# A change to a kernel

A Trainium2 kernel in Tile. Each change is traced through the code before it is run; then its result is given, and at the end why.

## The inputs

From the reference program:

~~~python
D_MODEL = 1024
BATCH = 1
SEQ = 256
DEPTH = 2
HEAD_DIM = 64
GROUP_WIDTH = D_MODEL // 2
GROUP_HEADS = GROUP_WIDTH // HEAD_DIM
RW_HEADS = GROUP_HEADS
RW_DIM = GROUP_WIDTH
DECAY_LORA = 64
AAA_LORA = 64
GATE_LORA = 128
RW_GN_EPS = 64e-5
MLA_HEADS = GROUP_HEADS
MLA_NOPE = HEAD_DIM
MLA_ROPE = HEAD_DIM // 2
MLA_V = HEAD_DIM
MLA_Q_RANK = D_MODEL // 4
MLA_KV_RANK = D_MODEL // 8
FOX_HEADS = GROUP_HEADS
FOX_DIM = GROUP_WIDTH
MOBA_HEADS = GROUP_HEADS
MOBA_DIM = GROUP_WIDTH
MOBA_BLOCK = 256
MOBA_TOPK = 3
MOBA_Q_CHUNK = 32
Q_BLOCK = 128
ROPE_THETA = 10000.0
NORM_EPS = 1e-6
D_FF = 256 * ((8 * D_MODEL // 3 + 255) // 256)
N_EXPERTS = 8
TOP_K = 2
D_EXPERT = 7 * D_MODEL // 2
RW_SIZES = (RW_DIM, RW_DIM, RW_DIM, DECAY_LORA, AAA_LORA, GATE_LORA)
RW_COLS = sum(RW_SIZES)
MLA_SIZES = (MLA_Q_RANK, MLA_KV_RANK, MLA_ROPE)
IN0_COLS = RW_COLS + sum(MLA_SIZES)
FOX_SIZES = (FOX_DIM, FOX_DIM, FOX_DIM, FOX_HEADS)
FOX_COLS = sum(FOX_SIZES)
def setup_inputs(seed: int = 0) -> dict:
    key = jax.random.key(seed)
    ks = iter(jax.random.split(key, 40))
    D = D_MODEL
    def nrm(shape, scale):
        return scale * jax.random.normal(next(ks), shape, jnp.float32)
    def gain(n):
        return 1.0 + nrm((n,), 0.05)
    return {
        'x': nrm((BATCH, SEQ, D), 1.0),
        'norm_mix_0': gain(D),
        'w_in_0': nrm((D, IN0_COLS), D ** -0.5),
        'shift_mu_0': jax.random.uniform(next(ks), (RW_COLS,), jnp.float32, 0.2, 0.8),
        'rw_w0_0': jax.random.uniform(next(ks), (RW_DIM,), jnp.float32, -6.0, -1.0),
        'rw_w2_0': nrm((DECAY_LORA, RW_DIM), DECAY_LORA ** -0.5),
        'rw_a0_0': nrm((RW_DIM,), 0.1),
        'rw_a2_0': nrm((AAA_LORA, RW_DIM), AAA_LORA ** -0.5),
        'rw_g2_0': nrm((GATE_LORA, RW_DIM), GATE_LORA ** -0.5),
        'rw_kk_0': 0.85 + nrm((RW_DIM,), 0.05),
        'rw_ka_0': 1.0 + nrm((RW_DIM,), 0.05),
        'rw_rk_0': nrm((RW_HEADS, HEAD_DIM), 0.1),
        'rw_lnx_g_0': gain(RW_DIM),
        'rw_lnx_b_0': nrm((RW_DIM,), 0.02),
        'mla_qnorm_0': gain(MLA_Q_RANK),
        'mla_wuq_0': nrm((MLA_Q_RANK, MLA_HEADS * (MLA_NOPE + MLA_ROPE)), MLA_Q_RANK ** -0.5),
        'mla_kvnorm_0': gain(MLA_KV_RANK),
        'mla_wukv_0': nrm((MLA_KV_RANK, MLA_HEADS * (MLA_NOPE + MLA_V)), MLA_KV_RANK ** -0.5),
        'w_out_0': nrm((MIX0_OUT, D), MIX0_OUT ** -0.5),
        'norm_ffn_0': gain(D),
        'ffn_wg_0': nrm((D, D_FF), D ** -0.5),
        'ffn_wu_0': nrm((D, D_FF), D ** -0.5),
        'ffn_wd_0': nrm((D_FF, D), D_FF ** -0.5),
        'norm_mix_1': gain(D),
        'w_in_1': nrm((D, IN1_COLS), D ** -0.5),
        'fox_bf_1': 3.0 + nrm((FOX_HEADS,), 0.5),
        'w_out_1': nrm((MIX1_OUT, D), MIX1_OUT ** -0.5),
        'norm_ffn_1': gain(D),
        'router_1': nrm((D, N_EXPERTS), D ** -0.5),
        'moe_wg_1': nrm((N_EXPERTS, D, D_EXPERT), D ** -0.5),
        'moe_wu_1': nrm((N_EXPERTS, D, D_EXPERT), D ** -0.5),
        'moe_wd_1': nrm((N_EXPERTS, D_EXPERT, D), D_EXPERT ** -0.5),
        'final_norm': gain(D),
    }
def setup_inputs(seed=0):
    import zlib
    import numpy as np
    out = dict(_drawn_inputs(seed))
    spreads = {}
    factors = {'rw_lnx_b_0': 4.024, 'mla_qnorm_0': 3.06}
    for name, (base, spread) in spreads.items():
        noise = np.random.default_rng([zlib.crc32(name.encode()), seed]).standard_normal(out[name].shape)
        drawn = base * np.exp(spread * noise) if base else spread * noise
        out[name] = __import__('jax').numpy.asarray(drawn.astype(out[name].dtype))
    for name, factor in factors.items():
        out[name] = (out[name] * factor).astype(out[name].dtype)
    return out
~~~

## The kernel

This version passes the check below. Parts that the changes do not touch are left out, as marked.

~~~python
import math
from contextlib import ExitStack, contextmanager
import numpy as np
import concourse.bass as bass
import concourse.tile as tile
from concourse import mybir
from concourse.bass import ds
F32 = mybir.dt.float32
F32R = mybir.dt.float32r
BF = mybir.dt.bfloat16
I32 = mybir.dt.int32
I16 = mybir.dt.int16
# ... lines 13 to 23 left out
DE = 3584
NFC = DE // 512
# ... lines 26 to 36 left out
def _consts():
# ... lines 38 to 40 left out
    same = p[:, None] // 64 == p[None, :] // 64
# ... lines 42 to 64 left out
    k = {"fold": np.concatenate([np.eye(64), np.eye(64)]).astype(f),
         "place": np.broadcast_to(np.array(PLACE, f), (128, 8)).copy(),
         "number": np.broadcast_to(e.astype(f), (128, 8)).copy()}
    return c, d, k, np.concatenate(msk, 1)
_CST, _CSL, _CSK, _MSK = _consts()
# ... lines 70 to 78 left out
_VOFF = {}
# ... lines 80 to 84 left out
def build(tc, I, out, dbg=None, upto=99):
    with ExitStack() as es:
        _build(tc, tc.nc, es, I, out, dbg or {}, upto)
def _build(tc, nc, es, I, out, dbg, upto):
    const = es.enter_context(tc.tile_pool(name="const", bufs=1))
# ... lines 90 to 94 left out
    def right(stack, name, bufs):
        return stack.enter_context(tc.tile_pool(name=name, bufs=bufs, side="right", reuse_waits="tile"))
# ... lines 97 to 106 left out
    def ps(shape, name, tag="ps"):
        return banks[tag].tile(shape, F32, name=name, tag=tag)
    @contextmanager
    def in_order(start=None):
        traced = nc.cur_bb.bb.instructions
        start = len(traced) if start is None else start
# ... lines 113 to 123 left out
    def load_pieces(src, n, piece, mid=None):
        raws = []
        for j in range(0, n, piece):
# ... lines 127 to 129 left out
            raws.append(raw[:, :w])
            if len(raws) == 2 and mid is not None:
# ... lines 132 to 138 left out
    def split_raw(raw):
# ... lines 140 to 142 left out
        split_to(hi[:, :w], lo[:, :w], raw)
        return hi[:, :w], lo[:, :w]
    def split_to(hi, lo, src):
        nc.scalar.copy(out=hi, in_=src)
        nc.vector.tensor_tensor(out=lo, in0=src, in1=hi.bitcast(F32), op=OP.subtract)
    def mm3(o, a, b, start, stop):
        nc.tensor.matmul(o, lhsT=a[0], rhs=b[0], start=start, stop=False)
        nc.tensor.matmul(o, lhsT=a[1], rhs=b[0], start=False, stop=False)
        nc.tensor.matmul(o, lhsT=a[0], rhs=b[1], start=False, stop=stop)
# ... lines 152 to 154 left out
    ident = const.tile([128, 128], F32, name="ident")
    csk = const.tile([128, NCSK], F32, name="csk")
    before = ExitStack()
# ... lines 158 to 161 left out
    def gain(k, n=D, t=None, o=0, eng=None):
        g = t if t is not None else b4([128, D], "gain")
# ... lines 164 to 178 left out
    def preload(func, after=None):
        after = eps if after is None else after.bitcast(F32)
        nc.scalar.activation(dummy, after, func, bias=eps, scale=0.0)
# ... lines 182 to 187 left out
    def late_consts(pool):
# ... lines 189 to 193 left out
        nc.gpsimd.tensor_copy(identb, ident)
# ... lines 195 to 198 left out
    class Blocks:
        def __init__(self, n, name, alloc):
            self.t = [(alloc([128, 4, S], name + "h", F32R), alloc([128, 4, S], name + "l", F32R))
                      for _ in range(-(-n // 4))]
# ... lines 203 to 210 left out
    half = (slice(0, 512), slice(512, 1024))
    def rsqrt(y, x, t):
        nc.vector.tensor_scalar(t.bitcast(I32), x.bitcast(I32), 1, None, op0=OP.logical_shift_right)
        nc.vector.tensor_scalar(y.bitcast(I32), t.bitcast(I32), -1.0, float(0x5F3759DF), op0=OP.mult, op1=OP.add)
        for _ in range(3):
# ... lines 216 to 218 left out
    def rstd(tb, junk, mid=None):
        ss = small.tile([128, 2], F32, name="ss", bufs=4)
        for q in range(2):
            o = junk[:, half[q % (junk.shape[-1] // 512)]]
            nc.scalar.activation(o, h[:, tb, half[q]], AF.Square, accum_out=ss[:, q:q + 1])
        if mid is not None:
# ... lines 225 to 228 left out
        if mid is None:
            nc.vector.reciprocal(rs, rs)
        return rs
    class Norm:
# ... lines 233 to 237 left out
        def scale(self, tb, q):
            c = half[q]
            nc.vector.scalar_tensor_tensor(self.t[tb][:, c], h[:, tb, c], self.rs, self.g[:, c],
                                           op0=OP.mult, op1=OP.mult)
        def transpose(self, tb, q, tag="ps"):
            pt = ps([128, 4, 128], "pt", tag)
            for k in range(4):
                kb = 4 * q + k
                nc.tensor.transpose(pt[:, k, :], self.t[tb][:, kb * 128:(kb + 1) * 128], ident)
            return pt
        def block(self, tb, q, tag="ps"):
            hi, lo = self.u.four(q, tok(tb))
            split_to(hi, lo, self.transpose(tb, q, tag))
    class First:
# ... lines 252 to 254 left out
        def split(self, i):
# ... lines 256 to 258 left out
            nc.scalar.copy(out=hi, in_=raw)
# ... lines 260 to 262 left out
        def run(self, N, sink, tag="ps", at=2):
            acc = [ps([128, self.n], "tp", tag) for _ in range(2)]
            for j, (i, tb) in enumerate(((0, 0), (1, 0), (2, 0), (0, 1), (1, 1), (2, 1), (3, 0), (3, 1))):
                if j == at:
                    for q in range(2):
                        N.block(1, q)
                if i not in self.w:
                    self.split(i)
                tok_step(acc, N.u, self.w[i], self.n, i, tb)
                if i == 3:
                    sink(tb, acc[tb])
    def ring_gain(k):
        return gain(k, t=wraw.tile([128, D], F32, name="raw", tag="raw"))
    def norm_tiles(stack, t=None):
        up = right(stack, "u", 4)
        if t is None:
            tp = right(stack, "un", 2)
            t = [tp.tile([128, D], F32, name="un") for _ in range(2)]
# ... lines 281 to 293 left out
    def last_down(dp, hook, N, first, ptag):
        hook.append(lambda: first and N.block(0, 0, ptag))
        for step in dp:
            if step == "tail":
# ... lines 298 to 300 left out
            if step == "first":
                break
# ... lines 303 to 308 left out
        run(dp)
# ... lines 310 to 317 left out
    def attention(att, qT, kT, vtok, scale, res, tags):
# ... lines 319 to 321 left out
        y = [b4([128, NH, 64], "yt") for _ in range(2)]
        for hh in range(NH):
# ... lines 324 to 334 left out
            nc.vector.tensor_reduce(mx[:, 0:1], sc[:, 0:128], axis=AX.X, op=OP.max)
            nc.vector.tensor_reduce(mx[:, 1:2], sc[:, 128:384], axis=AX.X, op=OP.max)
# ... lines 337 to 345 left out
            for b in range(3):
                nc.tensor.transpose(pt[:, b * 128:(b + 1) * 128], P[:, b * 128:(b + 1) * 128], ident)
            PT = att.tile([128, 384], F32, name="PTs")
            if j % 2:
                nc.scalar.copy(out=PT, in_=pt)
# ... lines 351 to 364 left out
        for tb in range(2):
            pt = ps([128, 4, 128], "pt", tP)
            yf = y[tb].rearrange("p h v -> p (h v)")
            for k in range(4):
                nc.tensor.transpose(pt[:, k, :], yf[:, k * 128:(k + 1) * 128], ident)
            hi, lo = y_.four(0, tok(tb))
            split_to(hi, lo, pt)
            yield
        res.append(y_)
    def down_proj(src, nk, y, func=None, tag="acc", hook=(), ahead=0):
# ... lines 375 to 380 left out
        acc = [[ps([128, 512], "acc", tag) for _ in range(2)] for _ in range(2)]
        steps = [(k, tb) for k in range(nk - tail) for tb in range(2)]
        steps += [(k, tb) for tb in range(2) for k in range(nk - tail, nk)]
        for k, tb in steps:
# ... lines 385 to 387 left out
            if k == nk - tail and tb == 0 and func is not None:
                preload(func, y(nk - 1)[0][:, 0:1])
            for q in range(2):
                c = half[q]
                mm3(acc[tb][q], a, (w[k][0][:, c], w[k][1][:, c]), k == 0, k == nk - 1)
# ... lines 393 to 400 left out
    def tok_step(acc, u, w, n, i, tb):
        for k in range(2):
            kb = 2 * i + k
            c = slice(k * n, (k + 1) * n)
            mm3(acc[tb], u(kb, tok(tb)), (w[0][:, c], w[1][:, c]), kb == 0, kb == 7)
    due = []
    def tok_proj(src, n, u, sink, tag="ps"):
        sp = stream(src, 8 * n, piece=2 * n)
        acc = [ps([128, n], "tp", tag) for _ in range(2)]
        w = {}
        for i, tb in ((0, 0), (1, 0), (0, 1), (1, 1), (2, 0), (2, 1), (3, 0), (3, 1)):
# ... lines 412 to 420 left out
    def col_proj(src, nb, m, u, sink):
        sp = stream(src, nb * 8 * m, piece=8 * m)
        for j in range(nb):
            wh, wl = sp(j)
            a = ps([m, S], "cp")
            for kb in range(8):
                s = slice(kb * m, (kb + 1) * m)
                mm3(a, (wh[:, s], wl[:, s]), u(kb), kb == 0, kb == 7)
            sink(j, a)
            yield
    def run(*gens):
        gens = list(gens)
        while gens:
            for g in list(gens):
                if next(g, "end") == "end":
                    gens.remove(g)
    def first_steps(gen, n):
        for _ in range(n):
            next(gen)
            yield
    def spread(gen, every, fill):
        for n, _ in enumerate(gen):
            if n % every == every - 1:
                next(fill, None)
        run(fill)
    def chain(*gens):
        for g in gens:
            yield from g
    def rope(alloc, dst, src, tab, d, tb, nh):
        co = tab[:, tb, None, 0:d].to_broadcast([128, nh, d])
        a, b = (alloc("rope", nh * d).rearrange("p (h d) -> p h d", d=d) for _ in range(2))
        hd = d // 2
        nc.vector.tensor_tensor(out=a, in0=src, in1=co, op=OP.mult)
        nc.vector.tensor_tensor(out=b[:, :, 0:hd], in0=src[:, :, hd:d],
                                in1=tab[:, tb, None, d:d + hd].to_broadcast([128, nh, hd]), op=OP.mult)
        nc.vector.tensor_tensor(out=b[:, :, hd:d], in0=src[:, :, 0:hd],
                                in1=tab[:, tb, None, d + hd:2 * d].to_broadcast([128, nh, hd]), op=OP.mult)
        nc.vector.tensor_tensor(out=dst, in0=a, in1=b, op=OP.add)
    with ExitStack() as l0:
        set_banks(l0, ps=4, pp0=2, pp1=2)
# ... lines 461 to 473 left out
        nc.sync.dma_start(ident, I["ident"])
# ... lines 475 to 477 left out
        N = Norm(g0, [b4([128, D], "un") for _ in range(2)], b4)
# ... lines 479 to 490 left out
        mo = _VOFF["mu"][0]
        nc.vector.tensor_scalar(omu, vec[:, mo:mo + 14], -1.0, 1.0, op0=OP.mult, op1=OP.add)
# ... lines 493 to 506 left out
        sg, aa, gg, Pt, iP, kn, bb, k2, sq = ({} for _ in range(9))
# ... lines 508 to 535 left out
        def decay(b):
            L = b1("L")
# ... lines 538 to 544 left out
        def keys(bs):
            a = ps([128, 2, 2, 2], "nn")
            for i, b in enumerate(bs):
# ... lines 548 to 556 left out
            for tb in range(2):
                nc.tensor.transpose(t[:, tok(tb)], rn[:, tb].rearrange("p a b -> p (a b)"), ident)
            rT = b1("rT")
            nc.scalar.copy(out=rT[0:4], in_=t)
            yield
            for i, b in enumerate(bs):
# ... lines 563 to 573 left out
        Y, bonus, mv = {}, {}, {}
# ... lines 575 to 580 left out
        def pair(p):
# ... lines 582 to 587 left out
            bd = [blockdiag("bdx", bufs=6)[:, 0] for _ in range(3)]
# ... lines 589 to 594 left out
            for s in halves:
                nc.scalar.copy(out=bV[s, :, s], in_=c4(v[s]))
                for w in range(2):
                    nc.scalar.copy(out=bCR[s, w, :, s], in_=KR[s, :, w, :])
            G = [rt.tile([128, 2, 4, 128], F32, name=f"G{w}") for w in range(2)]
            for w, lh in enumerate((bB, bK)):
# ... lines 601 to 611 left out
            nc.gpsimd.tensor_copy(U, ident[:, None, :].to_broadcast([128, 4, 128]))
# ... lines 613 to 620 left out
            X = rt.tile([128, 4, 128], F32, name="X")
            nc.gpsimd.memset(X, 0.0)
# ... lines 623 to 626 left out
            for w, lh in enumerate((bB, bK, bV)):
                g = ps([128, 4, 128], "tk", pp)
                for c in range(4):
                    nc.tensor.transpose(g[:, c, :], lh[:, c, :], ident)
                if w < 2:
                    nc.scalar.copy(out=tk[w], in_=g)
                else:
                    for s in halves:
                        nc.scalar.copy(out=vs[s], in_=g[s, :, s])
            yield
            for lv in range(1, 6):
# ... lines 638 to 641 left out
                g = ps([128, 4, 128], "X", pp)
                for c in range(4):
                    nc.tensor.matmul(g[:, c, :], lhsT=An[:, c, :], rhs=T[:, c, :], start=True, stop=True)
                nc.scalar.copy(out=part(X, lv, 0), in_=part(g, lv, 0))
                yield
                g = ps([128, 4, 128], "dU", pp)
                for c in range(4):
                    nc.tensor.matmul(g[:, c, :], lhsT=X[:, c, :], rhs=U[:, c, :], start=True, stop=True)
# ... lines 650 to 658 left out
            Y[p] = b1("Y")
            mv[p] = rt.tile([128, 4, 2], F32, name="mv")
            Sp = None
            for c in range(4):
# ... lines 663 to 667 left out
                nc.scalar.copy(out=W, in_=w_)
# ... lines 669 to 686 left out
                y_ = ps([128, 64], "Y", pp)
# ... lines 688 to 691 left out
                nc.scalar.copy(out=c4(Y[p])[:, c, :], in_=y_)
                bn = rt.tile([128, 6], F32, name="bn")
                nc.vector.bn_stats(bn, c4(Y[p])[:, c, :])
# ... lines 695 to 699 left out
        def finish(p, table=False):
            if not ya:
                ya.append(Blocks(4, "ya", b4))
            Yc = c4(Y[p])
# ... lines 704 to 718 left out
            for c in range(4):
                nc.tensor.transpose(g[:, c, :], bd[:, c, :], ident)
# ... lines 721 to 727 left out
            split_to(hi, lo, y_)
# ... lines 729 to 733 left out
        def lat_sink(tb, acc):
# ... lines 735 to 743 left out
            nc.scalar.copy(out=kr[:, tb, :], in_=acc[:, 384:416])
        def lat_T():
            for tb in range(2):
                pt = ps([128, 3, 128], "pt")
                for k in range(3):
                    nc.tensor.transpose(pt[:, k, :], lat[tb][:, k * 128:(k + 1) * 128], ident)
                split_to(lat_[0][:, :, tok(tb)], lat_[1][:, :, tok(tb)], pt)
                yield
        def mla():
# ... lines 753 to 756 left out
            def heads_T(w, src):
                for g in range(2):
                    t = qkT[w, g] = b4([128, 4, S], "qkT")
                    for hp in range(2):
                        pt = ps([96, 2, 2, 128], "qkT")
                        for hh in range(2):
                            for tb in range(2):
                                nc.tensor.transpose(pt[:, hh, tb, :], src[tb][:, 4 * g + 2 * hp + hh, :], ident)
                        (nc.scalar.copy if hp % 2 else nc.vector.tensor_copy)(
# ... lines 766 to 769 left out
            q_ = [b4([128, NH, 96], "qtok") for _ in range(2)]
            for tb in range(2):
                qf = q_[tb].rearrange("p h d -> p (h d)")
                for o, n in ((0, 512), (512, 256)):
                    a = ps([128, n], "mq")
                    for k in range(2):
                        mm3(a, lt(k, tb), (uq[k][0][:, o:o + n], uq[k][1][:, o:o + n]), k == 0, k == 1)
                    nc.scalar.copy(out=qf[:, o:o + n], in_=a)
                rope(b1, q_[tb][:, :, 64:96], q_[tb][:, :, 64:96], tab, 32, tb, NH)
                yield
            yield from heads_T(0, q_)
            ukh, ukl = stream(I["mla_w"][:, 1536:2560], 1024)(0)
            k_ = [b4([128, NH, 96], "ktok") for _ in range(2)]
            vt = b4([128, 2, NH, 64], "vtok")
            for tb in range(2):
                for g in range(2):
                    a = ps([128, 4, 128], "mk")
                    s = slice(g * 512, (g + 1) * 512)
                    mm3(a.rearrange("p h d -> p (h d)"), lt(2, tb), (ukh[:, s], ukl[:, s]), True, True)
                    nc.scalar.copy(out=k_[tb][:, 4 * g:4 * g + 4, 0:64], in_=a[:, :, 0:64])
# ... lines 790 to 794 left out
            yield from heads_T(1, k_)
            yield from attention(att, lambda hh, tb: qkT[0, hh // 4][0:96, hh % 4, tok(tb)],
# ... lines 797 to 800 left out
        with in_order(mark):
            first.run(N, lat_sink, at=3)
        late_consts(rt)
        proj = col_proj(w0s[:, 0:14336], 14, 128, u, rw_sink)
        for _ in range(4):
            next(proj)
        gates()
        next(proj)
# ... lines 809 to 811 left out
        for _ in range(3):
            next(proj)
            next(ky)
        def more():
            next(proj)
            yield
            next(proj)
# ... lines 819 to 822 left out
            for _ in range(3):
                next(proj)
                next(ky)
                yield
            out_gates()
            yield from proj
        def lockstep(pairs, *fills):
            pairs = list(pairs)
            n = 0
            while pairs:
                for g in list(pairs):
                    if next(g, "end") == "end":
                        pairs.remove(g)
                for fill, start in fills:
                    if n >= start:
                        next(fill, None)
# ... lines 839 to 851 left out
        end = [finish(2, True), finish(3, True)]
        with in_order(mark):
            for step in "ffoooofofofofo":
                if step == "o":
                    next(out_, None)
                else:
                    next(end[0], None)
                    end.reverse()
# ... lines 860 to 865 left out
        N = Norm(ring_gain("norm_ffn_0"), *norm_tiles(u0))
        first, _ = last_down(out_, hook, N, (I["ffn_gu"][:, 0:4096], 512), "pp1")
# ... lines 868 to 870 left out
    with ExitStack() as l0:
        set_banks(l0, ps=4, acc=4)
# ... lines 873 to 876 left out
        held = {}
        def gu_tok_sink(i):
            def sink(tb, acc):
# ... lines 880 to 885 left out
                pt = ps([128, 4, 128], "pt")
                for k in range(4):
                    nc.tensor.transpose(pt[:, k, :], hm[:, k * 128:(k + 1) * 128], ident)
                hi, lo = hid.four(0, tok(tb))
                split_to(hi, lo, pt)
            return sink
        def gu_sink(j, acc):
# ... lines 893 to 900 left out
            split_to(hi, lo, hm)
        with in_order(mark):
            first.run(N, gu_tok_sink(0), "acc")
        run(tok_proj(I["ffn_gu"][:, 4096:8192], 512, u, gu_tok_sink(1), "acc"))
        run(col_proj(I["ffn_gu"][:, 8192:], 2 * (NFB - 4), 128, u, gu_sink))
        u0.close()
        wraw0 = right(es, "wraw0", NRAW0)
# ... lines 908 to 914 left out
        N = Norm(ring_gain("norm_mix_1"), *norm_tiles(l1, [t[:, tb] for tb in range(2)]))
# ... lines 916 to 928 left out
    with l1:
        mp = right(l1, "fox", 1)
        set_banks(psl1, ps=4, S=2, P=1, O=1)
# ... lines 932 to 946 left out
        fz = [b4([NH, 4, S], "fz") for _ in range(2)]
# ... lines 948 to 968 left out
        def q_sink(j, acc):
            nc.scalar.copy(out=qz[0][0:64, 2 * j, :], in_=acc[0:64])
            nc.scalar.copy(out=qz[0][64:128, 2 * j + 1, :], in_=acc[64:128])
# ... lines 972 to 974 left out
        def v_sink(i):
            def sink(tb, acc):
                nc.scalar.copy(out=vts[i][:, tb].rearrange("p h v -> p (h v)"), in_=acc)
# ... lines 978 to 983 left out
        def qk_sink(w):
            def sink(tb, acc):
# ... lines 986 to 989 left out
                def turned():
                    pt = ps([128, 4, 128], "pt")
                    for k in range(4):
                        nc.tensor.transpose(pt[:, k, :], rf[:, k * 128:(k + 1) * 128], ident)
                    t = tok(tb)
                    if w:
                        nc.scalar.copy(out=kT[:, :, t], in_=pt)
                    else:
                        zz = qz[1].rearrange("p (j i) s -> p j i s", i=2)
                        nc.scalar.copy(out=zz[0:64, :, 0, t], in_=pt[0:64])
                        nc.scalar.copy(out=zz[64:128, :, 1, t], in_=pt[64:128])
                due.append(turned)
            return sink
        ring = [wraw0] * NRAW0
        def load(src, eng=None):
            p = ring.pop(0)
            ring.append(p)
            if p is wraw:
                return stream(src, 2048)
            raw = a8([128, 2048], "mraw") if p is a8p else p.tile([128, 2048], F32, name="mraw", tag="mraw")
# ... lines 1010 to 1012 left out
        def load_early():
            early.append(load(I["moe"][0, 0, len(early)]))
        yc, yd = [], []
        with in_order(mark):
            first.run(N, v_sink(0))
        load_early()
        load_early()
        run(col_proj(w1s[:, 0:64], 1, 8, u, f_sink))
        run(col_proj(w1s[:, 64:4160], 4, 128, u, q_sink))
        load_early()
        run(col_proj(w1s[:, 4160:8256], 4, 128, u, k_sink))
# ... lines 1024 to 1036 left out
    N = Norm(ring_gain("norm_ffn_1"), [t[:, tb] for tb in range(2)])
    for kb in range(8):
        nc.gpsimd.tensor_scalar(rw[:, kb, :], rw[:, kb, :], V("nf", kb), None, op0=OP.mult)
# ... lines 1040 to 1058 left out
    def turn(tb, q, copy):
        pt = ps([128, 4, 128], "pt", "S")
        for k in range(4):
            nc.tensor.transpose(pt[:, k, :], h[:, tb, (4 * q + k) * 128:(4 * q + k + 1) * 128], ident)
        copy(out=tT[:, tb, 4 * q:4 * q + 4], in_=pt)
    def logits(tb, ks):
        for kb in ks:
            nc.tensor.matmul(lg[tb][:, 0, :], lhsT=tT[:, tb, kb, :], rhs=rw[:, kb, :], start=kb == 0, stop=kb == 7)
    def gained(tb):
        for c in half:
            nc.gpsimd.tensor_tensor(out=N.t[tb][:, c], in0=h[:, tb, c], in1=N.g[:, c], op=OP.mult)
    def scaled(tb):
        for c in half:
# ... lines 1072 to 1074 left out
    def top2(tb, between=None):
# ... lines 1076 to 1082 left out
        if between is not None:
# ... lines 1084 to 1089 left out
    def slots1():
# ... lines 1091 to 1096 left out
        set_banks(es, ps=3, gu=2, hT=1, Y=2)
# ... lines 1098 to 1106 left out
    def gates():
        nc.vector.tensor_reduce(gm[:, :, 0], L, axis=AX.X, op=OP.max)
        nc.vector.tensor_tensor(out=comb, in0=L, in1=gm[:, :, 0:1].to_broadcast([128, 2, NE]), op=OP.subtract)
        for tb in range(2):
            nc.scalar.activation(comb[:, tb], comb[:, tb], AF.Exp, scale=scales[tb])
        yield
        preload(AF.Silu, comb[:, 0, 0:1])
        nc.vector.tensor_tensor(out=comb, in0=comb, in1=mb, op=OP.mult)
        nc.vector.tensor_reduce(gm[:, :, 1], comb, axis=AX.X, op=OP.add)
        nc.vector.reciprocal(gm[:, :, 1], gm[:, :, 1])
        nc.vector.tensor_tensor(out=comb, in0=comb, in1=gm[:, :, 1:2].to_broadcast([128, 2, NE]), op=OP.mult)
        yield
        yield from turns()
    def sq8(ap):
        return ap.rearrange("p (i j) -> p i j", i=NE)
    def turns():
        nc.vector.tensor_copy(first_, cnt)
        nc.vector.tensor_scalar(first_[:, 0:1], cnt[:, 0:1], 1024.0, None, op0=OP.add)
        t = mt.tile([128, 256], F32, name="sel", bufs=1)
        cmp_ = t[:, 0:128].rearrange("p (w i j) -> p w i j", w=2, i=NE)
        turn_of = sq8(t[:, 128:192])
        lower(sq8(t[:, 192:256]))
        cj, ci = first_[:, None, :].to_broadcast([128, NE, NE]), first_[:, :, None].to_broadcast([128, NE, NE])
        nc.vector.tensor_tensor(out=cmp_[:, 0], in0=cj, in1=ci, op=OP.is_gt)
        nc.vector.tensor_tensor(out=cmp_[:, 1], in0=cj, in1=ci, op=OP.is_equal)
        yield
        nc.vector.tensor_tensor(out=cmp_[:, 1], in0=cmp_[:, 1], in1=sq8(t[:, 192:256]), op=OP.mult)
        nc.vector.tensor_reduce(place, cmp_.rearrange("p w i j -> p i w j"), axis=AX.XY, op=OP.add)
        nc.vector.tensor_tensor(out=turn_of, in0=place[:, None, :].to_broadcast([128, NE, NE]),
                                in1=C("place")[:, :, None].to_broadcast([128, NE, NE]), op=OP.is_equal)
        yield
        nc.vector.tensor_tensor(out=cmp_[:, 0], in0=turn_of, in1=C("number")[:, None, :].to_broadcast([128, NE, NE]), op=OP.mult)
        nc.vector.tensor_reduce(which, cmp_[:, 0], axis=AX.X, op=OP.add)
        nc.vector.tensor_copy(idx, which)
        yield
        for dst, src in ((rank_t, rank), (comb_t, comb)):
            nc.vector.tensor_tensor(out=cmp_, in0=turn_of[:, None].to_broadcast([128, 2, NE, NE]),
                                    in1=src[:, :, None, :].to_broadcast([128, 2, NE, NE]), op=OP.mult)
            nc.vector.tensor_reduce(dst, cmp_, axis=AX.X, op=OP.add)
            yield
        nc.vector.tensor_scalar(room, place, NLARGE - 0.5, 64.0, op0=OP.is_lt, op1=OP.mult)
        nc.vector.tensor_scalar(room, room, 64.0, None, op0=OP.add)
        nc.vector.tensor_tensor(out=first_, in0=cnt, in1=room, op=OP.subtract)
        nc.vector.tensor_reduce(overi, first_, axis=AX.X, op=OP.max)
        for s in range(1, NE):
            turn_reg[s] = nc.values_load(idx[0:1, s:s + 1], engines=[mybir.EngineType.SP], min_val=0, max_val=NE - 1,
                                         skip_runtime_bounds_check_because="one-hot sum of 0 to 7")
        yield
    turn_reg = {}
    gf = [None]
    def experts(kinds, late=None, hook=None):
        X, SEL = {}, {}
        side = [iter(())]
        last = len(kinds) - 1
        deferred = []
        def after(n, f):
            deferred.append([n, f])
        def tick():
            for d in list(deferred):
                d[0] -= 1
                if d[0] == 0:
                    deferred.remove(d)
                    d[1]()
        def weights(e, fc, j):
            if late is None or e == 0:
                return I["moe"][e, fc, j]
            return I["moe"][ds(turn_reg[e], 1), fc, j].rearrange("o p n -> (o p) n")
        def col(e, w):
            t = (rank, comb) if late is None or e == 0 else (rank_t, comb_t)
            return lambda tb: t[w][:, tb, e:e + 1]
        def dispatch(e, late=None):
            large = kinds[e] == "L"
            sel = mt.tile([128, 2, 128], F32, name="sel", bufs=1)
            rk = col(e, 0)
            def pick(tb):
                if large:
                    nc.vector.tensor_scalar(sel[:, tb, :], iota, rk(tb), None, op0=OP.is_equal)
                else:
                    nc.vector.tensor_scalar(sel[:, tb, :].rearrange("p (a b) -> p a b", a=2),
                                            iota[:, None, 0:64].to_broadcast([128, 2, 64]), rk(tb), None,
                                            op0=OP.is_equal)
            def gather(q, k, tb):
                c = slice((4 * q + k) * 128, (4 * q + k + 1) * 128)
# ... lines 1190 to 1195 stand in the diff
            yield
            x = X[e] = mo.tile([128, 2, 8, 128], F32R, name="x")
            if not large:
                X[e] = x[:, 0]
                pt = ps([128, 8, 64], "xT")
                for kb in range(8):
                    for tb in range(2):
                        nc.tensor.matmul(pt[:, kb, :], lhsT=N.t[tb][:, kb * 128:(kb + 1) * 128], rhs=sel[:, tb, 0:64],
# ... lines 1204 to 1211 stand in the diff
                    for q in range(2):
                        pts[q] = ps([128, 4, 128], "xT")
                        for k in range(4):
                            gather(q, k, 0)
                            if (q, k) == (1, 1):
                                next(late)
                    pick(1)
                    next(late, None)
# ... lines 1220 to 1240 stand in the diff
                if fc + 1 < NFC:
                    units += [(e, fc + 1, j) for j in range(4)]
                elif e < last:
                    units += [(e + 1, 0, j) for j in range(4)]
                units += [(e, fc, j) for j in (4, 5)]
        raws, ready = [(sp, i) for sp in early for i in range(2)], []
        del units[:len(early)], early[:]
        def load_unit(eng=None):
            sp = load(weights(*units.pop(0)), eng)
            raws.extend((sp, i) for i in range(2))
        def run_ahead(n=1 + AHEAD):
            while len(ready) < n and (raws or units):
                if not raws:
                    load_unit()
                    if not units:
                        gf[0] = gain("final_norm", t=wraw.tile([128, D], F32, name="raw", tag="raw"), eng=nc.sync)
                sp, i = raws.pop(0)
                ready.append(sp(i))
# ... lines 1259 to 1267 stand in the diff
            sums = {}
            for w in range(2):
# ... lines 1270 to 1288 stand in the diff
            sgt = mt.tile([128, 512], F32, name="msg", bufs=1)
            nc.scalar.activation(sgt, acc[0], AF.Silu)
            if end:
                preload(AF.Sqrt)
            nc.vector.tensor_tensor(out=sgt, in0=sgt, in1=acc[1], op=OP.mult)
            return sgt
        def fold(sums, end):
            H = mt.tile([128, 4, 128], F32R, name="mhh")
            t = mt.tile([128, 512], F32, name="mhl").rearrange("p (w f t) -> p w f t", w=2, f=4)
            pt = []
            def turned():
                pt.append(ps([128, 2, 4, 64], "hT", "hT"))
                for w in range(2):
                    for f in range(4):
                        nc.tensor.matmul(pt[0][:, w, f, :], lhsT=sums[w][:, f * 128:(f + 1) * 128], rhs=C("fold"),
                                         start=True, stop=True)
            def silu():
# ... lines 1306 to 1315 stand in the diff
            for f in range(4):
                nc.tensor.transpose(pt[:, f, :], sgt[:, f * 128:(f + 1) * 128], ident)
            hi = mt.tile([128, 4, 128], F32R, name="mhh")
            lo = mt.tile([128, 4, 128], F32R, name="mhl")
            split_to(hi, lo, pt)
            return hi, lo
        def down(e, fc, hd, Y, nx, every=0):
            large = kinds[e] == "L"
            turn = nx is not None and kinds[e if fc + 1 < NFC else e + 1] == "L"
            for f in range(4):
# ... lines 1326 to 1350 stand in the diff
                for q in range(2):
                    c = half[q]
                    a = ps([128, 512], "cmb")
                    nc.tensor.matmul(a, lhsT=sT[:, tb, :], rhs=yh[:, c], start=True, stop=False)
                    nc.tensor.matmul(a, lhsT=sT[:, tb, :], rhs=yl[:, c], start=False, stop=True)
                    nc.vector.scalar_tensor_tensor(h[:, tb, c], a, cb(tb), h[:, tb, c], op0=OP.mult, op1=OP.add)
                    for _ in range(3):
                        yield
        if late is not None:
            for _ in range(NRAW2):
                load_unit()
            load_unit(nc.gpsimd)
            for n in range(PRE):
                run_ahead(n + 1)
                yield
        run(dispatch(0, late))
        run_ahead()
        hd = gate_up(0, 0)
        def turned():
            nonlocal hd
            yield
            hd = hidden_T(hd)
        side[0] = turned()
        for e in range(len(kinds)):
            Y = [ps([128, 512], "Y", "Y") for _ in range(2)]
            for fc in range(NFC):
                if fc + 1 < NFC:
                    nx = gate_up(e, fc + 1)
                elif e < last:
# ... lines 1380 to 1398 stand in the diff
    last = 99
    for n, step in enumerate(out_):
        if step == "tail":
            mark = len(nc.cur_bb.bb.instructions)
        if step == "first":
            gained(0)
            scales[0] = rstd(0, junk)
            last = n
        if n == last + 1 and PRE:
            next(moe)
        if step is None and n == last + 2:
            for q in range(2):
                turn(0, q, nc.scalar.copy)
    gained(1)
    if PRE > 1:
        next(moe)
    def keep_warm(n):
        t = ps([128, 512], "warm", "ps")
        for _ in range(n):
            nc.tensor.matmul(t, lhsT=onesb, rhs=onesb[:, None, :].to_broadcast([128, 4, 128]), start=True, stop=True)
    logits(0, range(4))
    keep_warm(1)
    turn(1, 0, nc.scalar.copy)
    turn(1, 1, nc.vector.tensor_copy)
    keep_warm(1)
    logits(0, range(4, 8))
    top2(0)
    lg[1] = ps([128, 1, NE], "lg", "S")
    logits(1, range(6))
    nc.tensor.matmul(lg[0][:, 1, :], lhsT=trib, rhs=mb[:, 0], start=True, stop=True)
    logits(1, range(6, 8))
    slots(0, lg[0][:, 1])
    l1l.close()
    before.close()
    mt = left(es, "moet", 2)
    mo = left(es, "moe", 1)
    wraw3 = left(es, "wraw3", NRAW3)
    ring[:0] = [wraw] * (NWRAW // 2) + [a8p] + [wraw3] * NRAW3
    dump("h3", h)
    if upto <= 3:
        return
    if upto <= 4:
        return
    ov = out.rearrange("(t p) d -> p t d", p=128)
    def final():
        ot = [wraw.tile([128, D], F32, name="raw", tag="raw") for _ in range(2)]
        for tb in range(2):
            r = small.tile([128, 1], F32, name="rf", bufs=4)
            nc.scalar.activation(ot[tb], h[:, tb], AF.Square, accum_out=r)
            nc.scalar.activation(r, r, AF.Sqrt, bias=eps, scale=1.0 / D)
            nc.vector.reciprocal(r, r)
            for q in range(2):
                c = half[q]
                nc.vector.scalar_tensor_tensor(ot[tb][:, c], h[:, tb, c], r, gf[0][:, c], op0=OP.mult, op1=OP.mult)
                nc.sync.dma_start(ov[:, tb, c], ot[tb][:, c])
    with in_order(mark):
        run(moe)
        final()
    rv = nc.values_load(overi[0:1, 0:1])
    with tc.If(rv > 0):
        for tb in range(2):
            nc.vector.tensor_tensor(out=rank[:, tb], in0=rank[:, tb], in1=room, op=OP.subtract)
        run(experts("L" * NE))
        final()
    with tc.If(rv > 128):
        nc.vector.tensor_scalar(rank, rank, -128.0, None, op0=OP.add)
        run(experts("L" * NE))
        final()
def _cols(w, m=128):
    k, n = w.shape
    return w.reshape(k // 128, 128, n // m, m).transpose(1, 2, 0, 3).reshape(128, -1)
def _rows(w):
    k, n = w.shape
    return w.reshape(k // 128, 128, n).transpose(1, 0, 2).reshape(128, -1)
def layout(a):
    a = {k: np.asarray(v) for k, v in a.items()}
    f = np.float32
    w = a["w_in_0"]
    rk = [w[:, i * 512:(i + 1) * 512] for i in range(3)]
    blk = [w[:, 1536:1664], w[:, 1664:1792]]
    for i, b in ((1, 0), (1, 1), (0, 0), (2, 0), (0, 1), (2, 1), (1, 2), (1, 3), (0, 2), (2, 2), (0, 3), (2, 3)):
        blk.append(rk[i][:, b * 128:(b + 1) * 128])
# ... lines 1481 to 1501 left out
    moe = np.empty((NE, NFC, 6, 128, 2048), f)
    for i, n in enumerate(("moe_wg_1", "moe_wu_1")):
        v = a[n].reshape(NE, 2, 4, 128, NFC, 512).transpose(0, 4, 1, 3, 2, 5)
        moe[:, :, 2 * i:2 * i + 2] = v.reshape(NE, NFC, 2, 128, 2048)
    v = a["moe_wd_1"].reshape(NE, NFC, 2, 2, 128, D).transpose(0, 1, 2, 4, 3, 5)
    moe[:, :, 4:6] = v.reshape(NE, NFC, 2, 128, 2048)
    r = dict(x=a["x"].reshape(S, D), vec=vec, w_in_0=w_in_0, lora=lora,
# ... lines 1509 to 1512 left out
             ident=np.eye(128, dtype=f), cmask=_MSK, norm_mix_0=a["norm_mix_0"], norm_ffn_0=a["norm_ffn_0"], norm_mix_1=a["norm_mix_1"],
# ... lines 1514 to 1516 left out
def kernel(**inputs):
    import concourse.bacc as bacc
    from concourse.bass_utils import run_bass_kernel_spmd
    arrays = layout(inputs)
    nc = bacc.Bacc("TRN2", target_bir_lowering=False, num_devices=1)
    I = {k: nc.dram_tensor(f"in_{k}", v.shape, mybir.dt.from_np(v.dtype), kind="ExternalInput").ap()
# ... lines 1523 to 1528 left out
~~~

## The check

Each version is built for the chip and then run in the instruction-level simulator with its race detector on. The run must end, and the outputs must be finite and agree with the reference within bounds. A version can fail by a data race, a semaphore race, a deadlock, NaN or inf, wrong values, a read of memory that it has not written, or a refusal by the build. The simulator fills memory that was never written with NaN and refuses most reads of bytes that still belong to an earlier tile. Tile gives a tile its slot at its first write; tiles of one tag take their slots in the order in which the code first writes them, while other ready work may be reordered; a deadlock over slots is found when the kernel is built. The race detector takes semaphore waits and drains, with what follows from them, as order. Queue order serves between TensorE's matmuls and transposes, except in the row-tile case below; on another engine it does not order a compute instruction's write after an earlier compute instruction's read, whatever the distance. It also counts as data races, when nothing orders them, two engines on one PSUM bank and 32-partition quadrant, reads included; two matmuls from different row tiles of one tiling mode into one bank and quadrant; and two Pool instructions in which different Q7 cores both read or both write the same 16 partitions, the cores being counted from each operand's start partition. A wait on an engine's compute instruction covers its earlier compute instructions. Most reads of SBUF or PSUM bytes last written under another tensor's name are refused, padding included.

## Change 1, to the kernel above

~~~diff
--- before.py
+++ after.py
@@ -1190,6 +1190,16 @@
                 nc.tensor.matmul(pts[q][:, k, :], lhsT=N.t[tb][:, c], rhs=sel[:, tb, :],
                                  start=tb == 0 and (k == 0 or late is None), stop=tb == 1 and (k == 3 or late is None))
             pts = {}
+            def parts(q):
+                split_to(x[:, 0, 4 * q:4 * q + 4], x[:, 1, 4 * q:4 * q + 4], pts[q])
+            def turned():
+                pt = ps([128, 2, 128], "selT")
+                for tb in range(2):
+                    nc.tensor.transpose(pt[:, tb, :], sel[:, tb, :], ident)
+                yield
+                sT = SEL[e] = mt.tile([128, 2, 128], F32R, name="sT")
+                nc.scalar.copy(out=sT, in_=pt)
+                yield
             pick(0)
             if late is None:
                 pick(1)
@@ -1204,8 +1214,11 @@
                                          start=tb == 0, stop=tb == 1)
                     if kb % 2:
                         yield
+                yield from turned()
+                yield "parts"
+                for _ in range(2):
+                    yield
                 split_to(x[:, 0, :, 0:64], x[:, 0, :, 64:128], pt)
-                yield
             else:
                 if late is not None:
                     next(late)
@@ -1220,21 +1233,20 @@
                 for q in range(2):
                     if late is None:
                         pts[q] = ps([128, 4, 128], "xT")
-                    pt = pts[q]
                     for k in range(4):
                         if late is None:
                             gather(q, k, 0)
                         gather(q, k, 1)
-                        if k == 1:
+                        if k % 2:
                             yield
-                    split_to(x[:, 0, 4 * q:4 * q + 4], x[:, 1, 4 * q:4 * q + 4], pt)
-                    yield
-            pt = ps([128, 2, 128], "selT")
-            for tb in range(2):
-                nc.tensor.transpose(pt[:, tb, :], sel[:, tb, :], ident)
-            sT = SEL[e] = mt.tile([128, 2, 128], F32R, name="sT")
-            nc.scalar.copy(out=sT, in_=pt)
-            yield
+                    if late is not None:
+                        parts(q)
+                yield from turned()
+                if late is None:
+                    yield "parts"
+                    for q in range(2):
+                        yield
+                        parts(q)
         units = [(0, 0, j) for j in range(4)]
         for e in range(len(kinds)):
             for fc in range(NFC):
@@ -1259,9 +1271,12 @@
         def piece():
             run_ahead()
             return ready.pop(0)
-        def mm2(o, a, b, start, stop):
-            nc.tensor.matmul(o, lhsT=a, rhs=b[0], start=start, stop=False)
-            nc.tensor.matmul(o, lhsT=a, rhs=b[1], start=False, stop=stop)
+        def products(large, terms):
+            for o, a, b, start, stop in terms:
+                for i, x in enumerate(a if large else (a,)):
+                    nc.tensor.matmul(o, lhsT=x, rhs=b[0], start=start and i == 0, stop=False)
+            for o, a, b, start, stop in terms:
+                nc.tensor.matmul(o, lhsT=a[0] if large else a, rhs=b[1], start=False, stop=stop)
         def gate_up(e, fc):
             large = kinds[e] == "L"
             acc = []
@@ -1270,19 +1285,19 @@
                 a = ps([128, 512], "gu", "gu")
                 for i in range(4):
                     wh, wl = piece()
+                    terms = []
                     for k in range(2):
                         kb = 2 * i + k
                         c = slice(k * 512, (k + 1) * 512)
-                        if large:
-                            mm3(a, (X[e][:, 0, kb, :], X[e][:, 1, kb, :]), (wh[:, c], wl[:, c]), kb == 0, kb == 7)
-                        else:
-                            mm2(a, X[e][:, kb, :], (wh[:, c], wl[:, c]), kb == 0, kb == 7)
+                        x = (X[e][:, 0, kb, :], X[e][:, 1, kb, :]) if large else X[e][:, kb, :]
+                        terms.append((a, x, (wh[:, c], wl[:, c]), kb == 0, kb == 7))
+                    products(large, terms)
                     tick()
                     next(side[0], None)
                 acc.append(a)
                 if not large:
                     t = sums[w] = mt.tile([128, 512], F32, name=("msg", "mhl")[w], **({} if w else {"bufs": 1}))
-                    after(1, lambda t=t, a=a: nc.scalar.copy(out=t, in_=a))
+                    after(1 if (e, fc) == (last, NFC - 1) else 3, lambda t=t, a=a: nc.scalar.copy(out=t, in_=a))
             end = (e, fc) == (last, NFC - 1)
             if not large:
                 return fold(sums, end)
@@ -1306,10 +1321,12 @@
                 nc.scalar.activation(t[:, 0], pt[0][:, 0], AF.Silu)
                 if end:
                     preload(AF.Sqrt)
+            def times():
                 nc.vector.tensor_tensor(out=t[:, 1], in0=t[:, 0], in1=pt[0][:, 1], op=OP.mult)
-            after(2, turned)
-            after(3, silu)
-            after(4, lambda: split_to(H[:, :, 0:64], H[:, :, 64:128], t[:, 1]))
+            def parts():
+                split_to(H[:, :, 0:64], H[:, :, 64:128], t[:, 1])
+            for n, f in zip((2, 3, 3, 4) if end else (4, 8, 8, 11), (turned, silu, times, parts)):
+                after(n, f)
             return H
         def hidden_T(sgt):
             pt = ps([128, 4, 128], "hT", "hT")
@@ -1326,25 +1343,21 @@
                 wh, wl = piece()
                 if turn and f == (3 if (e, fc) != (last, NFC - 2) else 2):
                     nx = hidden_T(nx)
-                for q in range(2):
-                    c = half[q]
-                    start, stop = fc == 0 and f == 0, fc == NFC - 1 and f == 3
-                    if large:
-                        mm3(Y[q], (hd[0][:, f, :], hd[1][:, f, :]), (wh[:, c], wl[:, c]), start, stop)
-                    else:
-                        mm2(Y[q], hd[:, f, :], (wh[:, c], wl[:, c]), start, stop)
-                    if every:
-                        next(side[0], None)
+                x = (hd[0][:, f, :], hd[1][:, f, :]) if large else hd[:, f, :]
+                products(large, [(Y[q], x, (wh[:, half[q]], wl[:, half[q]]), fc == 0 and f == 0, fc == NFC - 1 and f == 3)
+                                 for q in range(2)])
+                for _ in range(every):
+                    next(side[0], None)
                 tick()
             return nx
-        def combine(e, Y):
+        def combine(e, Y, wait):
             yh, yl = mo.tile([128, D], F32R, name="yh"), mo.tile([128, D], F32R, name="yl")
             for q in range(2):
+                for _ in range(wait if q == 0 else 2):
+                    yield
                 c = half[q]
                 split_to(yh[:, c], yl[:, c], Y[q])
-                yield
-                if q == 0:
-                    yield
+            yield
             sT = SEL[e]
             cb = col(e, 1)
             for tb in range(2):
@@ -1380,19 +1393,22 @@
                     nx = gate_up(e + 1, 0)
                 else:
                     nx = None
-                swap = fc == NFC - 2 and e < last
-                if swap:
+                if fc == NFC - 3 and e < last:
+                    side[0] = nxt = dispatch(e + 1)
+                    hd = down(e, fc, hd, Y, nx, 2)
+                    for step in nxt:
+                        if step == "parts":
+                            break
+                    side[0] = iter(())
+                elif fc == NFC - 2 and e < last:
                     side[0] = nxt
-                hd = down(e, fc, hd, Y, nx, swap)
-                if swap:
-                    run(side[0])
-                if fc == 3 and e < last:
-                    nxt = dispatch(e + 1)
-                    next(nxt)
+                    hd = down(e, fc, hd, Y, nx, 1)
+                    run(nxt)
+                else:
+                    hd = down(e, fc, hd, Y, nx)
                 if (e, fc) == (0, 1) and hook is not None:
                     side[0] = hook()
-            side[0] = combine(e, Y)
-            next(side[0])
+            side[0] = combine(e, Y, 3 if e < last else 0)
         run(side[0])
     ring[:0] = [wraw2] * NRAW2 + [a8p]
     moe = experts(KIND, slots1(), gates)
~~~

### Trace

1. The hunks in order.
   - Dispatch, hunk 1: adds closures `parts(q)` (ACT/DVE write `x` from `pts[q]`) and `turned()` (tag `ps` bank, `SEL[e]`, two yields).
   - Dispatch, small path: `yield from turned()`, `yield "parts"`, two yields, then the split into `x`.
   - Dispatch, large path: yields at k = 1 and 3; the splits come after `"parts"` when `late is None`.
   - `mm2` and `mm3` become `products`, with regrouped matmuls into tags `gu` and `Y`.
   - The sums copies, `fold` steps and `tick` counts move (tags `msg`, `mhl`, `mhh`, `hT`).
   - `down` takes `every` as a count of side steps per f. `combine` gains `wait`.
   - The driver starts dispatch at fc = 4, stops it at `"parts"`, and resumes it at fc = 5 after `gate_up(e, 6)`.

2. `products` in `gate_up`. For i = 0 the terms are kb = 0 and 1 on one bank `a`. Small kind: kb0·hi with start True, kb1·hi, kb0·lo, kb1·lo. Only the first clears has_written, so the others add. For i = 3 the last matmul is kb = 7 with `stop=True`. The large kind starts only at `i == 0`, and both a[0] and a[1] multiply b[0], then a[0] multiplies b[1]: the same three products as `mm3`. In `down` the two terms are different banks, each started once at fc = 0, f = 0. The sums are intact, and TensorE writes land in issue order as the Trainium skill states under "PSUM — Partial Sum Buffer".

3. Deferred steps for a small chunk. Could `H` be read before its split? After `gate_up(e, fc+1)` come 4 ticks in `down(e, fc)` and 8 in the next `gate_up`: 12. The copy of sums[1] fires at 3, `turned` at 4, `silu` and `times` at 8, `parts` at 11, so all are traced before the next `down`. The copy of sums[0] fires at tick 3 of w = 1. The next `msg` write is at 4 + 4 + 3 = 11, past the read at 4. `mhl` has two slots: sums[1] is read at 4, t is read at 11, and the next sums[1] is written at 15. The `hT` bank is read until 8 and next written at 16. The last chunk has only 4 ticks before its use, and its steps are 1, 2, 3, 3, 4. The opening chunk would have only 8, but the driver passes it through `hidden_T`, the large form. These close.

4. `combine` against the new `Y`. With wait 3, the side steps in `gate_up(e+1, 1)` are: 1 to 3 wait, 4 splits Y[0], 5 waits, 6 splits Y[1]. There are 8 steps in that call, and the new `Y` is first written in `down(e+1, 0)` afterwards. Both reads precede that write. `combine` has 3 + 2 + 1 + 12 = 18 yields; `gate_up` calls at fc = 0 to 4 offer 40 steps, so it ends before `side[0]` is replaced. At the last expert wait is 0 and `run` drains it.

5. PSUM tag `ps`, three banks. A large dispatch holds pts[0], pts[1] and `selT`, which is three. `selT` is released by the copy into `sT`. `gate_up(e, 6)` uses `gu` only. No fourth bank is asked for before the parts are split. This closes.

6. Tile `x`. `mo = left(es, "moe", 1)` gives tag `x` one slot, and `x = X[e] = mo.tile(...)` takes it at the first `split_to`. X[e] is last read in `gate_up(e, 6)`, called in iteration fc = 5. Do the new splits stay behind it?
   - Iteration fc = 4: `gate_up(e, 5)` runs, then `side[0] = nxt = dispatch(e + 1)`, then `down(e, 4, hd, Y, nx, 2)`. The loop `for _ in range(every): next(side[0], None)` makes 2 steps for each of 4 values of f: 8 in all.
   - Small generator: step 1 is the yield after the picks. Steps 2 to 5 are kb = 1, 3, 5, 7. Steps 6 and 7 are the two in `turned()`. Step 8 returns `"parts"`.
   - Large generator with `late is None`: step 1; steps 2 to 5 at (q, k) = (0,1), (0,3), (1,1), (1,3); steps 6 and 7; step 8 returns `"parts"`.
   - In both kinds the eighth step, at f = 3, swallows the marker and `next` discards it.

7. What follows. `for step in nxt: if step == "parts": break` resumes after the marker. It receives None twice, never matches, and exhausts the generator. The small `split_to(x[:, 0, :, 0:64], ...)`, or both large `parts(q)`, is therefore traced in iteration 4, before `gate_up(e, 6)`. At fc = 5 `run(nxt)` finds an empty generator.

8. Does the early split block? The new `x` cannot get the only slot until every reader of X[e] is done, and those include the matmuls of `gate_up(e, 6)`. That chunk consumes 8 pieces. Pieces beyond the run-ahead are split by `nc.scalar.copy` and a vector subtract in `split_to`, traced after the x split on the same two engines. Main expert work runs under `with in_order(mark): run(moe)`. If that holds ACT and DVE to traced order, the x split waits for matmuls that wait for weight splits queued behind it, a closed cycle over slots. The body of `in_order` is left out. If it holds only TensorE, the weight splits may pass and no cycle forms. The tick counts placing ACT copies suggest that traced order matters on ACT too, which is inference.

9. Weighing. The arithmetic, the PSUM banks and the deferred steps close. The fault on the page is the swallowed marker: it puts the one-slot `x` write ahead of the last reads of the old tile, from the first expert change onward. No overwrite would follow, because the slot waits for the release; the expected failure is a cycle found at build. The doubt is the unprinted body of `in_order`. The forecast is a deadlock.

Verdict before the run: it deadlocks (chance of passing: 27 in 100).

### Result

The version deadlocked.

~~~text
DeadlockException: Deadlock detected!
Tile x_6882 (needed by I-6946, InstTensorCopy from kernel.py::146) is waiting for a slot of tag 'x' (without tag= or offset=, a tile's tag is its name) of pool 'moe' (bufs=1); all of that tag's slots are held by x_5976.
Tile mraw_7346 (needed by I-7347, InstDMACopy from kernel.py::1010) is waiting for a slot of tag 'mraw' (without tag= or offset=, a tile's tag is its name) of pool 'wraw0' (bufs=4); all of that tag's slots are held by mraw_6949, mraw_6971, mraw_6994, mraw_7328.
If the tiles on a line above must be live at the same time, raise bufs= for their tag or give some of them another tag.
  line 1541, in kernel: with tile.TileContext(nc) as tc:
~~~

## Trying a fix

Steps 6 to 8 found it: the swallowed `"parts"` puts the split's write of x_6882 before `gate_up(e, 6)` finishes reading x_5976. Tag x has bufs=1, and mraw_7346 waits behind it. The repair must cap the side steps at seven.

~~~diff
--- before.py
+++ after.py
@@ -1395,5 +1395,6 @@
                     nx = None
                 if fc == NFC - 3 and e < last:
-                    side[0] = nxt = dispatch(e + 1)
+                    nxt = dispatch(e + 1)
+                    side[0] = first_steps(nxt, 7)
                     hd = down(e, fc, hd, Y, nx, 2)
                     for step in nxt:
~~~

`first_steps(nxt, 7)` stops before the marker in both kinds, so the driver's loop takes it and breaks. At fc = 5, `down` has four side steps and needs three, which trace the x write after `gate_up(e, 6)`. The three `ps` banks suffice, since `selT` is released and that call uses only `gu`. A small risk remains in the moved deferred copies, the order of their slots, and left-out lines, which this deadlock may have hidden. Chance of passing: 87 in 100.

The patched version passed the check.

The run bears out that the split into the new `x` has to be traced after `gate_up(e, 6)`, and it shows that the three `ps` banks suffice; the patched version was not run on a chip. The patch cures the fault and gives up no part of the change. "must cap the side steps at seven" is too strict: a smaller cap also leaves the marker to the loop, and one more `yield` before each `yield "parts"` is another place to mend. That `mraw_7346` waits behind the split rests on left-out lines.

## Why change 1 failed

A tag's slot goes to the new tile at its first write, and that write waits until every reader of the old tile is done. `mo = left(es, "moe", 1)` gives `x` one slot, so the split into it has to be traced after the last chunk of the old expert wherever that chunk's own inputs may queue behind it.

The earlier kernel kept this order without a marker: it took one step of `dispatch` at `fc == 3` and the rest at `NFC - 2`, after the last `gate_up` of the expert. Moving the `mo.tile` call alone would not help.

On a chip. The build stops while the instructions are being ordered, so no program exists and nothing reaches a chip.

The trace in hindsight. Steps 6 and 7 decided it, and their counts hold: 4 × 2 side steps against 1 + 4 + 2 + 1 in either kind. Step 1's line that the driver stops dispatch at `"parts"` and resumes it at fc = 5 gives the intent of the hunk, not what the code does; steps 6 and 7 correct it. Step 8 rested on the left-out body of `in_order` and left open whether the weight splits could pass the early `x` split. The first result settles that a deadlock forms, and its second line adds that all four `wraw0` slots of `mraw` were held, which the trace did not name. The patched version keeps `products`, the delayed ticks, and the `Y` and `ps` banks unchanged and passes, in agreement with steps 2 to 5.

To carry over. When a generator yields a marker that its driver must stop at, count the steps every earlier caller takes from it and check that none discards the marker, above all where the code behind it writes a tile with a single slot whose old readers are traced later.
